# A change to a kernel

A Trainium2 kernel in raw Bass. Each change is traced through the code before it is run; then its result is given, and at the end why.

## The inputs

From the reference program:

~~~python
D_MODEL = 1024
BATCH = 1
SEQ = 512
DEPTH = 2
RMS_EPS = 1e-6
L2_EPS = 1e-6
CHUNK = 64
CONV_K = 4
GDN_HEADS = 4
GDN_DK = 128
GDN_DV = 128
HGRN_HEADS = 4
HGRN_DK = 128
HGRN_DV = 128
RET_HEADS = 4
RET_DK = D_MODEL // RET_HEADS
RET_DV = 2 * RET_DK
ROPE_BASE = 10000.0
N_GROUPS = 4
EXPERTS_PER_GROUP = 4
N_EXPERTS = N_GROUPS * EXPERTS_PER_GROUP
D_EXPERT = 256
TOP_K_INNER = 2
N_EVEN = (DEPTH + 1) // 2
N_ODD = DEPTH // 2
GDN_QK_W = GDN_HEADS * GDN_DK
GDN_V_W = GDN_HEADS * GDN_DV
GDN_CONV_W = 2 * GDN_QK_W + GDN_V_W
HGRN_K_W = HGRN_HEADS * HGRN_DK
HGRN_V_W = HGRN_HEADS * HGRN_DV
EVEN_SPLITS = (GDN_CONV_W, GDN_V_W, GDN_HEADS, GDN_HEADS, HGRN_K_W, HGRN_K_W, HGRN_V_W, HGRN_V_W)
EVEN_IN = sum(EVEN_SPLITS)
EVEN_MIX_W = GDN_V_W + HGRN_V_W
RET_QK_W = RET_HEADS * RET_DK
RET_V_W = RET_HEADS * RET_DV
ODD_SPLITS = (RET_QK_W, RET_QK_W, RET_V_W, RET_V_W)
ODD_IN = sum(ODD_SPLITS)
ODD_MIX_W = RET_V_W
kernel_name = 'hybrid_gdn_hgrn2_retnet_hmoe'
def setup_inputs(seed: int = 0) -> dict:
    key = jax.random.key(seed)
    ks = jax.random.split(key, 24)
    f32 = jnp.float32
    def normal(k, shape, scale):
        return scale * jax.random.normal(k, shape, f32)
    def gain(k, shape):
        return 1.0 + 0.02 * jax.random.normal(k, shape, f32)
    dt = jnp.exp(jax.random.uniform(ks[6], (N_EVEN, GDN_HEADS), f32, math.log(1e-3), math.log(1e-1)))
    return {
        'x': normal(ks[0], (BATCH, SEQ, D_MODEL), 1.0),
        'norm_mix_w': gain(ks[1], (DEPTH, D_MODEL)),
        'norm_ffn_w': gain(ks[2], (DEPTH, D_MODEL)),
        'even_w_in': normal(ks[3], (N_EVEN, D_MODEL, EVEN_IN), D_MODEL ** -0.5),
        'gdn_conv_w': normal(ks[4], (N_EVEN, CONV_K, GDN_CONV_W), CONV_K ** -0.5),
        'gdn_a_log': jnp.log(jax.random.uniform(ks[5], (N_EVEN, GDN_HEADS), f32, 1.0, 16.0)),
        'gdn_dt_bias': dt + jnp.log(-jnp.expm1(-dt)),
        'gdn_norm_w': gain(ks[7], (N_EVEN, GDN_DV)),
        'hgrn_lb_logits': normal(ks[8], (DEPTH + 1, HGRN_K_W), 0.1),
        'hgrn_norm_w': gain(ks[9], (N_EVEN, HGRN_DV)),
        'even_w_out': normal(ks[10], (N_EVEN, EVEN_MIX_W, D_MODEL), EVEN_MIX_W ** -0.5),
        'odd_w_in': normal(ks[11], (N_ODD, D_MODEL, ODD_IN), D_MODEL ** -0.5),
        'ret_norm_w': gain(ks[12], (N_ODD, RET_DV)),
        'odd_w_out': normal(ks[13], (N_ODD, ODD_MIX_W, D_MODEL), ODD_MIX_W ** -0.5),
        'router_c_w': normal(ks[14], (DEPTH, D_MODEL, N_GROUPS), D_MODEL ** -0.5),
        'router_c_b': normal(ks[15], (DEPTH, N_GROUPS), 0.01),
        'router_f_w': normal(ks[16], (DEPTH, D_MODEL, N_EXPERTS), D_MODEL ** -0.5),
        'router_f_b': normal(ks[17], (DEPTH, N_EXPERTS), 0.01),
        'moe_w_gate_up': normal(ks[18], (DEPTH, N_EXPERTS, D_MODEL, 2 * D_EXPERT), D_MODEL ** -0.5),
        'moe_w_down': normal(ks[19], (DEPTH, N_EXPERTS, D_EXPERT, D_MODEL), D_EXPERT ** -0.5),
        'final_norm_w': gain(ks[20], (D_MODEL,)),
    }
def setup_inputs(seed=0):
    import zlib
    import numpy as np
    out = dict(_drawn_inputs(seed))
    spreads = {}
    factors = {'hgrn_lb_logits': 8.0,
     'ret_norm_w': 4.38,
     'router_c_b': 4.778,
     'router_f_b': 4.415,
     'final_norm_w': 2.957}
    for name, (base, spread) in spreads.items():
        noise = np.random.default_rng([zlib.crc32(name.encode()), seed]).standard_normal(out[name].shape)
        drawn = base * np.exp(spread * noise) if base else spread * noise
        out[name] = jnp.asarray(drawn.astype(out[name].dtype))
    for name, factor in factors.items():
        out[name] = (out[name] * factor).astype(out[name].dtype)
    return out
~~~

## The kernel

This version passes the check below. Parts that the changes do not touch are left out, as marked.

~~~python
from contextlib import ExitStack
import concourse.bass as bass
from concourse import mybir
import numpy as np
F32 = mybir.dt.float32
F32R = mybir.dt.float32r
I32 = mybir.dt.int32
I8 = mybir.dt.int8
U32 = mybir.dt.uint32
ALU = mybir.AluOpType
ACT = mybir.ActivationFunctionType
AX = mybir.AxisListType
P = 128
SEQ = 512
DM = 1024
NT = SEQ // P
KD = DM // P
NH = 4
DK = 128
CH = 64
NC = SEQ // CH
RDV = 512
RDK = 256
NE = 16
NG = 4
EPG = 4
FE = 256
EPS = 1e-6
NRAW = 6
NSPL = 4
SLOT_TILES = NE + 7
EMPTY = 4096.0
LEVELS = (32, 16, 8, 4, 2, 1)
EVEN_COL = {"q": 0, "k": 512, "v": 1024, "z": 1536, "hq": 2056, "hf": 2568, "hi": 3080, "hg": 3592}
BLOCKS = [("even_in", n, EVEN_COL[n]) for n in ("q", "k", "v", "hf", "hq", "hi", "z", "hg")]
BLOCKS += [("even_out", 0, 0), ("even_out", 0, 512)]
for pair in range(2):
    BLOCKS += [("odd_in", ("rq", pair), 512 * pair), ("odd_in", ("rk", pair), 1024 + 512 * pair),
               ("odd_in", ("rv", 2 * pair), 2048 + 1024 * pair), ("odd_in", ("rv", 2 * pair + 1), 2560 + 1024 * pair),
               ("odd_in", ("rg", 2 * pair), 4096 + 1024 * pair), ("odd_in", ("rg", 2 * pair + 1), 4608 + 1024 * pair)]
BLOCKS += [("odd_out", kh, c) for kh in range(2) for c in (0, 512)]
MOE_AT = (10, 26)
MOE_PIECE = (4 * 10, 4 * 26 + 6 * NE)
NPIECE = 4 * len(BLOCKS) + 12 * NE
def first_piece(db):
    return 4 * db + (6 * NE if db >= MOE_AT[0] else 0)
def rot_index(db):
    return [b for b, (_, w, _) in enumerate(BLOCKS) if isinstance(w, tuple) and w[0] in ("rq", "rk")].index(db)
def evac_engine(db):
    return "dve" if BLOCKS[db][0].endswith("out") else "act"
def evac_count(db, t):
    return 4 * sum(evac_engine(b) == evac_engine(db) for b in range(db)) + t + 1
def lo_by_dve(i):
    return any(m + 4 <= i < m + 6 * NE for m in MOE_PIECE)
def lo_count(i):
    return sum(lo_by_dve(j) == lo_by_dve(i) for j in range(i + 1)) + 4 * lo_by_dve(i)
def schedule():
    s = [("norm", 0), ("consts",)]
    def block(db, side=((), (), (), ())):
        for kp in range(4):
            s.append(("piece", db, kp))
            s.extend(side[kp])
        s.append(("evac", db))
    block(0)
    s.append(("ba",))
# ... lines 66 to 73 stand in the diff
            s.append(("gdn_inverse", T // 2))
    for c in range(NC):
        s.append(("scan", c))
        if c == 0:
            s.append(("evac", 3))
        s.append(("piece", 4 + c // 4, c % 4))
        if c < 4:
            s.append(("fcum", c))
        if c == 3:
            s.append(("evac", 4))
    s += [("evac", 5), ("hdiag",), ("piece", 6, 0)]
    for n in range(len(LEVELS)):
        s.append(("hlevel", n))
        if n < 2:
            s.append(("onorm", 0, (2 * n, 2 * n + 1)))
        if n == 2:
            s.append(("piece", 6, 3))
        if n in (2, 3):
            s += [("evac_gate", 6, 2 * n - 4), ("evac_gate", 6, 2 * n - 3)]
        if n < 2:
            s.append(("piece", 6, n + 1))
        if n > 2:
            s.append(("piece", 7, n - 3))
    s += [("hstate",), ("piece", 7, 3)]
    for T in range(NT + 1):
        if T < NT:
            s += [("hscan", 2 * T), ("hscan", 2 * T + 1)]
        if T > 0:
            s += [("onorm", 1, (T - 1,)), ("evac_gate", 7, T - 1)]
        if T > 1:
            s.append(("yT", 0, 0, (T - 2,)))
    s.append(("yT", 0, 0, (NT - 1,)))
    block(8)
    block(9)
    s.append(("norm", 1))
    s.append(("moe", 0))
    s.append(("norm", 2))
    for pair in range(2):
        b = 10 + 6 * pair
        h0, h1 = 2 * pair, 2 * pair + 1
        block(b)
        block(b + 1)
        block(b + 2)
        block(b + 3, ((), [("score", h0)], [("ro", h0)], ()))
        block(b + 4, ((), [("score", h1)], (), ()))
        s.append(("ro", h1))
        block(b + 5)
    for kh in range(2):
        s.append(("yT", 1, kh, tuple(range(NT))))
        block(22 + 2 * kh)
        block(23 + 2 * kh)
    s.append(("norm", 3))
    s.append(("moe", 1))
    s.append(("norm", 4))
    return s
def side_tiles(step):
# ... lines 130 to 143 left out
    if k == "gates":
        return [("gc", "dve")]
    if k == "l2":
        return [((n, T), "act" if n == "qb" else "dve") for T in range(NT) for n in ("qb", "kb")]
    if k == "gdn_decay":
        T = step[1]
# ... lines 150 to 155 left out
        for T in Ts:
# ... lines 157 to 162 left out
        for T in Ts:
            out += [(("X", 3, T), "dve"), (("XT", 3, T), "dve")]
        for T in Ts:
            out += [(("B", T), "act"), (("BT", T), "act")]
        for T in Ts:
            out += [(("B2", T), "act")]
        for T in Ts:
            out += [(("N2", T), "dve")]
        for T in Ts:
            out += [(("IT", T), "act")]
        for T in Ts:
# ... lines 174 to 199 left out
def build(nc, a, out):
    ctx = ExitStack()
    with ctx:
# ... lines 203 to 224 left out
        S = sb("state", [P, 512])
# ... lines 226 to 233 left out
        ps = ctx.enter_context(nc.psum_tensor("ps", [P, 8, 512], F32))
        def reg(off, n):
            return ar[:, off:off + n]
        def v3(ap, k):
            return ap.rearrange("p (k n) -> p k n", k=k)
# ... lines 239 to 245 left out
        gc = small[:, 108:124]
        egc = small[:, 124:140]
        bege = small[:, 140:156]
        kde = small[:, 156:172]
# ... lines 250 to 253 left out
        rn = small[:, 244:276]
# ... lines 255 to 264 left out
        KT, VT = (v3(reg(2048 * n, 2048), 4) for n in (3, 4))
        AT0 = v3(reg(4096, 2048), 4)
        Y0 = v3(reg(10240, 4096), 4)
# ... lines 268 to 272 left out
        PA = [v3(reg(14336 + 1024 * n, 1024), 2) for n in range(8)] + \
# ... lines 274 to 311 left out
        def s_(name):
            if name not in SEM:
                SEM[name] = sem(name)
            return SEM[name]
# ... lines 316 to 387 left out
        def bc_h(ap, n=P):
            return ap.unsqueeze(2).broadcast_to([ap.shape[0], 4, n])
        def bc_m(ap, n=4):
            return ap.unsqueeze(1).broadcast_to([ap.shape[0], n, ap.shape[1]])
        def cols(T, w=P):
            return slice(T * w, T * w + w)
# ... lines 394 to 506 left out
        def _(pool):
            L = Line(pool, "pool")
            def lo(i):
# ... lines 510 to 513 left out
                pool.tensor_tensor(wl[:, i % NSPL, :, :], raw[:, i % NRAW, :, :], wh[:, i % NSPL, :, :].bitcast(F32),
                                   ALU.subtract).then_inc(lo_pool, 1)
# ... lines 516 to 567 left out
                        gather_ahead(it + 1, par)
                        pool.wait_ge(G, it * 4 + (32 * l + 2 * par + 3))
                        carry()
                        gather_now(it, par)
                        if par == 1 or not isinstance(it, int):
                            free_last(it, par)
                        scatter(it, par, it * 4 + (32 * l + 2 * par + 4))
                two_experts(0)
                with pool.Fori(1, NE // 2 - 1) as it:
                    two_experts(it)
                for par in range(2):
                    free_last(NE // 2 - 1, par)
                    scatter(NE // 2 - 1, par, 32 * l + 31 + par)
                free_last(NE // 2, 0)
                for q in range(2):
                    pool.wait_ge(s_(f"xg_loaded{q}"), 144 * (l + 1))
                pool.nop().then_inc(s_(f"ov_stored{l}"), 1)
                n = overflow_flag(pool, l)
                with pool.If(n > 0):
                    with pool.Fori(0, 7) as j:
                        pool.tensor_copy(cur[:, 0:1], idx[:, 0, bass.ds(j + NE, 1)].bitcast(U32)).then_inc(s_(f"ov_cur{l}"), 1)
                        pool.wait_ge(s_(f"ov_cur{l}"), j * 2 + 1)
                        pool.wait_ge(s_(f"ov_stored{l}"), j + 1)
                        carry()
                        pool.indirect_dma_start(out=xg[:, 0, :], out_offset=None, in_=hs_dram[l],
                                                in_offset=bass.IndirectOffsetOnAxis(ap=cur[:, 0:1], axis=0),
                                                bounds_check=last_row, oob_is_err=False).then_inc(s_(f"ov_x{l}"), 16)
                        pool.tensor_copy(cur[:, 2:3], idx[:, 1, bass.ds(j + NE, 1)].bitcast(U32)).then_inc(s_(f"ov_cur{l}"), 1)
                        pool.wait_ge(s_(f"ov_cur{l}"), j * 2 + 2)
                        pool.wait_ge(s_(f"ov_y{l}"), j * 2 + 2)
                        carry()
                        pool.indirect_dma_start(out=y2_dram[l], out_offset=bass.IndirectOffsetOnAxis(ap=cur[:, 2:3], axis=0),
                                                in_=ysb[:, 0, :], in_offset=None,
                                                bounds_check=last_pair_row, oob_is_err=False).then_inc(s_(f"ov_ydma{l}"), 16)
                        pool.wait_ge(s_(f"ov_ydma{l}"), j * 16 + 16)
                        pool.nop().then_inc(s_(f"ov_stored{l}"), 1)
                pool.nop().then_inc(s_("y_all_stored"), 1)
            pool.memset(mhalf, -0.5).then_inc(L.own, 1)
            L.n[L.own.name] = 1
            pool.wait_ge(L.own, 1)
            for _ in range(2):
                pool.nop().then_inc(s_("ysb_free"), 1)
            for step in SCHEDULE:
                if step[0] == "piece":
                    lo(first_piece(step[1]) + step[2] + 3)
                elif step[0] == "norm":
                    for T in range(NT):
                        pool.wait_ge(s_("norm_ss"), 4 * step[1] + T + 1)
                        L(pool.tensor_scalar(ms[:, T:T + 1], ss[:, T:T + 1], EPS, None, ALU.add))
                        pool.tensor_tensor(rs[:, T:T + 1], ms[:, T:T + 1], mhalf[:, 0:1], ALU.pow).then_inc(s_("norm_r"), 1)
# ... lines 618 to 623 stand in the diff
                    rsqrt(ors[:, 4 * Ts[0]:4 * Ts[0] + 4 * n], oss[:, 4 * Ts[0]:4 * Ts[0] + 4 * n], 4 * n, s_("o_ms"),
                          onorm_count(w, Ts), s_("o_r"))
                elif step[0] == "evac" and BLOCKS[step[1]][1] and isinstance(BLOCKS[step[1]][1], tuple) and BLOCKS[step[1]][1][0] == "rg":
                    h = BLOCKS[step[1]][1][1]
                    rsqrt(ors[:, 0:4], oss[:, 0:4], 4, s_("ro_ms"), h + 1, s_("ro_r"))
                elif step[0] == "moe":
                    lo(MOE_PIECE[step[1]] + 3)
                    moe(step[1])
        @block.scalar
        def _(act):
            A = Line(act, "act")
            dense_reads = [0]
            def hi(i):
                if i >= NPIECE:
                    return
                act.wait_ge(raw_loaded[i % NRAW], 16 * (i // NRAW + 1))
                wait_spl_free(act, i)
                act.activation(wh[:, i % NSPL, :, :], raw[:, i % NRAW, :, :], ACT.Copy).then_inc(hi_done, 1)
            def dense_tile(db, t):
                act.wait_ge(dense_ready, 4 * db + t + 1)
                return ps[:, t, :]
            def load_consts():
                act.dma_start(wb(0), NORM_W[0].rearrange("(a n) -> a n", a=1).broadcast_to([P, DM])).then_inc(s_("wb_loaded"), 16)
                ld = s_("consts_loaded")
                dm = [(ident[:, :], a["c_ident"]), (U[:, :], a["c_U"]), (m16[:, :], a["c_m16"]), (moff[:, :], a["c_moff"]),
                      (lv_raw, a["c_lv"]), (resetm[:, :], a["c_reset"]),
                      (raw_vec[0:48, :], a["gdn_conv_w"][0].rearrange("j (g p) -> (j g) p", p=P)),
                      (raw_vec[48:60, :], a["hgrn_lb_logits"].rearrange("r (h p) -> (r h) p", p=P)),
                      (dtb, a["gdn_dt_bias"].broadcast_to([P, 4])), (alog, a["gdn_a_log"].broadcast_to([P, 4])),
                      (gnw[:, :], a["gdn_norm_w"].broadcast_to([P, P])), (hnw[:, :], a["hgrn_norm_w"].broadcast_to([P, P])),
                      (wba_raw, a["even_w_in"][0].rearrange("(p k) c -> p k c", k=KD)[:, :, 2048:2056])]
                for dst, src in dm:
                    act.dma_start(dst, src).then_inc(ld, 16)
            def consts():
                act.wait_ge(s_("consts_loaded"), 16 * 13)
                A(act.activation(wba_h[:, :, :], wba_raw, ACT.Copy), s_("wba_hi"))
                act.wait_ge(s_("lb_args"), 1)
                A(act.activation(lbt[:, 0:12], lbt[:, 0:12], ACT.Exp), s_("lb_exp"))
            def norm(n):
                if n in (1, 3):
                    load_wb(n)
                for T in range(NT):
                    act.wait_ge(*x_ready(n, T))
                    A(act.activation(squares(n), X[:, T, :], ACT.Square, scale=DM ** -0.5, accum_out=ss[:, T:T + 1]), s_("norm_ss"))
                if n == 4:
                    return
                for T in range(NT):
                    if n in (1, 3):
                        act.wait_ge(s_("h_ready"), 4 * n + T + 1)
                        act.dma_start(hs_dram[n // 2].rearrange("(T p) d -> T p d", p=P)[T], htok(n)[:, T % 2, :])\
                            .then_inc(s_(f"h_stored{T % 2}"), 16)
                    for g in range(2):
                        name = ("hT", n, T, g)
                        tile_is_ready(act, name)
                        src = v3(tile(name), 4)
                        if n in (1, 3):
                            A.read(act.activation(hTf[:, 4 * g:4 * g + 4, cols(T)], src, ACT.Copy), name)
                        else:
                            A(act.activation(HTH[:, 4 * g:4 * g + 4, cols(T)], src, ACT.Copy), s_("hT_hi_made"))
                    if n in (0, 2) and T == 2:
                        for i in range(3):
                            hi(first_piece(0 if n == 0 else MOE_AT[0]) + i)
            def load_wb(n):
                act.dma_start(wb(n), NORM_W[n].rearrange("(a n) -> a n", a=1).broadcast_to([P, DM])).then_inc(s_("wb_loaded"), 16)
            def yT(l, kh, Ts):
                act.wait_ge(dense_ready, 4 * {(0, 0): 8, (1, 0): 22, (1, 1): 24}[l, kh])
                for T in Ts:
                    for g in range(2):
                        name = ("yT", l, kh, T, g)
                        tile_is_ready(act, name)
                        A(act.activation(HTH[:, 4 * g:4 * g + 4, cols(T)], v3(tile(name), 4), ACT.Copy), s_("hT_hi_made"))
            def gates_act():
                act.wait_ge(s_("z_ready"), 1)
                A(act.activation(esp, esp, ACT.Exp, scale=-1.0), s_("gate_exp"))
                A(act.activation(alog, alog, ACT.Exp), s_("gate_exp"))
                A(act.activation(beta, beta, ACT.Tanh, scale=0.5), s_("gate_exp"))
                act.wait_ge(s_("sp_ready"), 1)
                A(act.activation(spt, spt, ACT.Ln), s_("gate_exp"))
                tile_is_read(act, "gc")
                A(act.activation(egc, gc, ACT.Exp), s_("egc_ready"))
            def tok(nm, T):
                name = ("tok", nm, T)
                tile_is_ready(act, name)
                dst = {"q": Y0[:, T, 0:512], "k": KT[:, T, :], "v": VT[:, T, :]}[nm]
                if nm == "v":
                    A.read(act.activation(dst, tile(name), ACT.Copy), name)
                    return
                A(act.activation(dst, tile(name), ACT.Copy))
                n = (nm == "k") * 4 + T
                if n >= 2:
                    act.wait_ge(s_("sq_reduced"), n - 1)
                A.read(act.activation(sqt[:, n % 2, :], tile(name), ACT.Square), name)
            def l2():
                for T in range(NT):
                    tile_is_ready(act, ("qb", T))
                    A.read(act.activation(QF[:, :, cols(T)], v3(tile(("qb", T)), 4), ACT.Copy), ("qb", T))
# ... lines 720 to 729 stand in the diff
            def gdn_inverse(pr):
                Ts = (2 * pr, 2 * pr + 1)
                def copy(name, dst, after=None):
                    tile_is_ready(act, name)
                    if after is not None:
                        tile_is_ready(act, after)
                    A.read(act.activation(dst, tile(name), ACT.Copy), name)
                for T in Ts:
                    copy(("P2", T), PA[5][:, T % 2, :])
                    copy(("P2T", T), PA[6][:, T % 2, :])
                for r in (1, 2):
                    for T in Ts:
                        last = ("P", r, T) if r == 1 else ("PT", r, T)
                        copy(("PT", r, T), PA[6][:, T % 2, :], last)
                        if r == 1:
                            copy(("P", r, T), PA[5][:, T % 2, :])
                for T in Ts:
                    copy(("B", T), PA[5][:, T % 2, :])
                    copy(("BT", T), PA[6][:, T % 2, :])
                for T in Ts:
                    copy(("B2", T), PA[4][:, T % 2, :])
                for T in Ts:
                    copy(("IT", T), PA[8][:, T % 2, :])
                for T in Ts:
                    copy(("u", T), VT[:, T, :])
                    tile_is_ready(act, ("wT", T))
                    A.read(act.activation(KF[:, :, cols(T)], v3(tile(("wT", T)), 4), ACT.Copy), ("wT", T))
            def scan_out(nm, c, c0):
                T, r = c // 2, slice(64 * (c % 2), 64 * (c % 2) + 64)
                tile_is_ready(act, (nm, c))
                A.read(act.activation(Y0[r, T, c0:c0 + 512], tile((nm, c))[r, :], ACT.Copy, scale=DK ** -0.5), (nm, c))
            def onorm(w, Ts):
                act.wait_ge(s_("scan_done"), 1)
                for T in Ts:
                    n = 8 + 4 * w + T
                    act.wait_ge(s_("sq_reduced"), n - 1)
                    A(act.activation(onsq[:, T % 2, :], Y0[:, T, 512 * w:512 * w + 512], ACT.Square), s_("o_sq"))
            def hgrn(step):
                n = {"hdiag": 0, "hlevel": step[1] + 1 if len(step) > 1 else 0}.get(step[0])
                if n is not None:
                    act.wait_ge(s_("lv_args"), n + 1)
                    A(act.activation(LE, LE, ACT.Exp), s_("lv_exp"))
                else:
                    act.wait_ge(s_("hk_decayed"), 1)
                    A(act.activation(LE, HB.rearrange("p h t -> p (h t)"), ACT.Exp), s_("lv_exp"))
                    for T in range(NT):
                        tile_is_ready(act, ("kd", T))
                        A.read(act.activation(KDT[:, T, :], tile(("kd", T)), ACT.Copy), ("kd", T))
            def fcum(t):
                act.wait_ge(s_("f_ready"), t + 1)
                A(act.activation(HQ[:, t, :], HB[:, t, :], ACT.Ln), s_("lf_ready"))
            def evac(db, ts_=tuple(range(4))):
# ... lines 782 to 795 left out
                elif which == "hf":
                    for t in range(4):
                        src = dense_tile(db, t)
                        A(act.activation(HK[:, t, :], src, ACT.Tanh, scale=0.5), rd)
# ... lines 800 to 845 left out
            def moe(l):
                m = MOE_PIECE[l]
                act.wait_ge(s_("r_cexp"), l + 1)
                A(act.activation(r_a, r_a, ACT.Exp), s_("r_exp"))
                act.wait_ge(s_("r_eexp"), l + 1)
                A(act.activation(ed, ed, ACT.Exp), s_("r_exp"))
# ... lines 852 to 917 left out
            for step in SCHEDULE:
# ... lines 919 to 943 left out
                elif k == "l2":
                    l2()
# ... lines 946 to 979 left out
        def _(dve):
            D = Line(dve, "dve")
            tt, ts, stt = dve.tensor_tensor, dve.tensor_scalar, dve.scalar_tensor_tensor
            def consts():
# ... lines 984 to 990 left out
                D(tt(v3(lbt[:, 0:12], 3), v3(lb3, 3), bc_m(lbs[:, 0:4], 3), ALU.subtract), s_("lb_args"))
# ... lines 992 to 996 left out
                D(ts(c1, lbs[:, 8:12], -0.5, 0.5, ALU.mult, ALU.add))
                D(tt(c2, lbs[:, 8:12], c1, ALU.add))
                dve.wait_ge(s_("wba_hi"), 1)
                D(tt(wba_l[:, :, :], wba_raw, wba_h[:, :, :].bitcast(F32), ALU.subtract), s_("wba_lo"))
# ... lines 1001 to 1008 left out
                    combine(moe_l, 1)
                dve.wait_ge(s_("wb_loaded"), 16 * (n + 1))
                for T in range(NT):
                    if T >= 2:
                        if n < 4:
                            tile_is_ready(dve, ("hT", n, T - 2, 1))
                        if n in (1, 3):
                            dve.wait_ge(s_(f"h_stored{T % 2}"), 32 * (n // 2) + 16)
                        if n == 4:
                            dve.wait_ge(s_(f"out_stored{T % 2}"), 16)
                    dve.wait_ge(s_("norm_r"), 4 * n + T + 1)
                    D(stt(htok(n)[:, T % 2, :], X[:, T, :], rs[:, T:T + 1], wb(n), ALU.mult, ALU.mult), s_("h_ready"))
                    if moe_l is not None and T + 2 < NT:
                        combine(moe_l, T + 2)
                    if n in (0, 2) and T >= 1:
                        lo_tiles(("hT", n, T - 1), T - 1)
                if n in (0, 2):
                    lo_tiles(("hT", n, 3), 3)
            his = [0]
            def lo_tiles(name, T):
                for g in range(2):
                    his[0] += 1
                    dve.wait_ge(s_("hT_hi_made"), his[0])
                    nm = name + (g,)
                    D.read(tt(HTL[:, 4 * g:4 * g + 4, cols(T)], v3(tile(nm), 4), HTH[:, 4 * g:4 * g + 4, cols(T)].bitcast(F32),
                              ALU.subtract), nm)
            def gate_inputs():
                tile_is_ready(dve, "ba_tok")
                D.read(dve.tensor_copy(ba, v3(tile("ba_tok")[:, 0:32], 4)), "ba_tok")
                D(tt(v3(zsp, 4), ba[:, :, 4:8], bc_m(dtb), ALU.add))
                D(ts(spt, zsp, -1.0, None, ALU.mult))
                D(tt(esp, zsp, spt, ALU.max))
                D(dve.tensor_copy(v3(beta, 4), ba[:, :, 0:4]), s_("z_ready"))
            def gates():
                dve.wait_ge(s_("gate_exp"), 3)
                D(ts(spt, esp, 1.0, None, ALU.add), s_("sp_ready"))
                D(ts(beta, beta, 0.5, 0.5, ALU.mult, ALU.add))
                dve.wait_ge(s_("gate_exp"), 4)
                D(stt(spt, zsp, 0.0, spt, ALU.max, ALU.add))
                D(stt(v3(gg, 4), v3(spt, 4), -1.0, bc_m(alog), ALU.mult, ALU.mult), s_("g_ready"))
                tile_is_ready(dve, "gc")
                D.read(dve.tensor_copy(gc, tile("gc")[:, 0:16]), "gc")
                dve.wait_ge(s_("egc_ready"), 1)
                D(tt(bege, beta, egc, ALU.mult))
            def tok(nm, T):
                if nm == "v":
                    return
                tile_is_read(dve, ("tok", nm, T))
                n = 4 * (nm == "k") + T
                D(dve.tensor_reduce(ssn[:, 4 * n:4 * n + 4], v3(sqt[:, n % 2, :], 4), AX.X, ALU.add), s_("sq_reduced"))
            def l2():
# ... lines 1060 to 1067 stand in the diff
            def gdn_decay(T):
                q = T % 2
# ... lines 1070 to 1086 stand in the diff
                for c in range(2):
                    D(dve.tensor_copy(egl[:, 2 * T + c, :], v3(PA[2][:, q, :], 4)[:, :, 64 * c + 63]))
                D(tt(QF[:, :, cols(T)], QF[:, :, cols(T)], v3(PA[2][:, q, :], 4), ALU.mult))
                D(tt(v3(PA[7][:, q, :], 4), bc_m(ident[:, :]), v3(PA[0][:, q, :], 4), ALU.subtract))
            def gdn_x1(T):
                q = T % 2
                h4 = slice(4 * T, 4 * T + 4)
                tile_is_read(dve, ("DT", T))
                D(tt(v3(PA[8][:, q, :], 4), bc_m(ident[:, :]), v3(PA[4][:, q, :], 4), ALU.subtract), s_("x1_ready"))
                D(tt(v3(PA[9][:, q, :], 4), v3(VT[:, T, :], 4), bc_h(beta[:, h4]), ALU.mult))
                D(tt(v3(PA[10][:, q, :], 4), v3(KT[:, T, :], 4), bc_h(bege[:, h4]), ALU.mult))
                D(tt(v3(KT[:, T, :], 4), v3(KT[:, T, :], 4), bc_h(kde[:, h4]), ALU.mult), s_("vk_ready"))
            def gdn_inverse(pr):
                Ts = (2 * pr, 2 * pr + 1)
                for r in (1, 2, 3):
                    for T in Ts:
                        q = T % 2
                        tile_is_ready(dve, ("XT", r, T))
                        D.read(tt(PA[7][:, q, :], PA[7][:, q, :], tile(("X", r, T)), ALU.add), ("X", r, T))
                        D.read(tt(PA[8][:, q, :], PA[8][:, q, :], tile(("XT", r, T)), ALU.add), ("XT", r, T))
                for T in Ts:
                    tile_is_read(dve, ("BT", T))
                    D(tt(v3(PA[0][:, T % 2, :], 4), bc_m(ident[:, :]), v3(PA[6][:, T % 2, :], 4), ALU.subtract), s_("n1_ready"))
                for T in Ts:
                    tile_is_ready(dve, ("N2", T))
                    D.read(tt(PA[1][:, T % 2, :], PA[0][:, T % 2, :], tile(("N2", T)), ALU.add), ("N2", T))
            def scan(c):
                T, r = c // 2, slice(64 * (c % 2), 64 * (c % 2) + 64)
                tile_is_read(dve, ("u", T))
                tile_is_ready(dve, ("sv", c))
                D.read(tt(vnew[r, :], VT[r, T, :], tile(("sv", c))[r, :], ALU.subtract), ("sv", c))
                D(tt(v3(Stmp[:, :], 4), v3(S[:, :], 4), bc_h(egl[:, c, :]), ALU.mult))
                tile_is_ready(dve, ("ss", c))
                D.read(tt(S[:, :], Stmp[:, :], tile(("ss", c)), ALU.add), ("ss", c))
                if c == NC - 1:
                    D(dve.memset(S[:, :], 0.0), s_("scan_done"))
            def onorm(w, Ts):
                for T in Ts:
                    dve.wait_ge(s_("o_sq"), 4 * w + T + 1)
                    D(dve.tensor_reduce(oss[:, 4 * T:4 * T + 4], v3(onsq[:, T % 2, :], 4), AX.X, ALU.add), s_("sq_reduced"))
                a_, b_ = 4 * Ts[0], 4 * Ts[-1] + 4
                D(ts(oss[:, a_:b_], oss[:, a_:b_], 1.0 / DK, EPS, ALU.mult, ALU.add), s_("o_ms"))
                dve.wait_ge(s_("o_r"), onorm_count(w, Ts))
                for T in Ts:
                    y = v3(Y0[:, T, 512 * w:512 * w + 512], 4)
                    D(tt(y, y, bc_h(ors[:, 4 * T:4 * T + 4]), ALU.mult))
            HBf = HB.rearrange("p h t -> p (h t)")
            HQf = HQ.rearrange("p h t -> p (h t)")
            HKf = HK.rearrange("p h t -> p (h t)")
            def halves(ap, s):
                return ap.rearrange("p (b s) -> p b s", s=2 * s)
            def level_args(n):
                if n == len(LEVELS):
                    b = halves(HBf, CH // 2)
                    D(tt(halves(LE, CH // 2), b[:, :, CH - 1:CH].broadcast_to([P, 2048 // CH, CH]), b, ALU.subtract), s_("lv_args"))
# ... lines 1142 to 1145 left out
                D(tt(e[:, :, 0:s], ref, b[:, :, 0:s], ALU.subtract))
                D(tt(e[:, :, s:2 * s], b[:, :, s:2 * s], ref, ALU.subtract), s_("lv_args"))
# ... lines 1148 to 1169 left out
            def hscan(c):
                D(tt(v3(Stmp[:, :], 4), v3(S[:, :], 4), bc_h(v3(LE, 4)[:, :, CH * c + CH - 1]), ALU.mult))
# ... lines 1172 to 1178 left out
            def evac(db, ts_=tuple(range(4))):
                kind, which, c0 = BLOCKS[db]
                if which in ("q", "k", "v") :
                    dst = {"q": QF, "k": KF, "v": VF}[which]
                    for t in range(4):
# ... lines 1184 to 1187 left out
                        D(ts(o, c, w[3], None, ALU.mult))
# ... lines 1189 to 1192 left out
                elif which == "hf":
                    for t in range(4):
                        dense_read_by_act(db, t)
                        D(ts(HB[:, t, :], HK[:, t, :], c1[:, t:t + 1], c2[:, t:t + 1], ALU.mult, ALU.add), s_("f_ready"))
                        D(ts(HK[:, t, :], HB[:, t, :], -1.0, 1.0, ALU.mult, ALU.add))
                elif which in ("z", "hg"):
                    wgt = gnw if which == "z" else hnw
                    w = int(which == "hg")
                    for t in ts_:
                        dense_read_by_act(db, t)
                        z = zt[:, t % 2, :]
                        y = Y0[:, t, 512 * w:512 * w + 512]
                        D(tt(v3(z, 4), v3(z, 4), bc_m(wgt[:, :]), ALU.mult))
                        D(tt(y, y, z, ALU.mult), s_("z_used"))
                elif kind == "odd_in" and which[0] in ("rq", "rk"):
                    dst = RQ if which[0] == "rq" else RK
                    dve.wait_ge(s_("ret_consts"), 48)
                    for hh in range(2):
# ... lines 1211 to 1213 left out
                        D(tt(dst[:, hh, 0, :], dst[:, hh, 0, :], rprod, ALU.subtract))
# ... lines 1215 to 1238 left out
            def ro(h):
                tile_is_read(dve, ("ro", h, NT - 1))
                D(ts(oss[:, 0:4], oss[:, 0:4], 1.0 / RDV, EPS, ALU.mult, ALU.add), s_("ro_ms"))
            def pick_first(dst, eq):
                D(tt(eq, eq, bc_m(first4), ALU.mult))
                D(dve.tensor_reduce(mx2, eq, AX.X, ALU.max))
                D(tt(dst, eq, bc_h(mx2, 4), ALU.is_equal))
            def route(l):
# ... lines 1247 to 1253 left out
                D(ts(lgT, ps[0:20, 3, :], lgb, None, ALU.add), s_("r_lgT"))
# ... lines 1255 to 1258 left out
                D(tt(r_b, c, bc_h(mx, 4), ALU.is_equal))
                D(tt(r_a, c, bc_h(mx, 4), ALU.subtract), s_("r_cexp"))
# ... lines 1261 to 1264 left out
                D(tt(r_b, fs, bc_h(mx, 4), ALU.is_equal))
# ... lines 1266 to 1268 left out
                D(tt(r_b, fs, bc_h(ed, 4), ALU.is_equal))
                pick_first(m2, r_b)
                D(tt(ed, ed, mx, ALU.subtract), s_("r_eexp"))
# ... lines 1272 to 1281 left out
                D(ts(mx, ed, 1.0, None, ALU.add))
# ... lines 1283 to 1289 left out
                D(ts(ovc, ncnt, 128.0, None, ALU.is_gt))
# ... lines 1291 to 1293 left out
                D(tt(ovt, ovi, ovc, ALU.subtract))
                D(ts(ovt, ovt, 128.0, 128.0 * NE - 128.0, ALU.mult, ALU.add))
                D(tt(ovt, ovt, offs16, ALU.subtract))
                D(ts(tmp64, slotv, 128.0, None, ALU.is_ge))
# ... lines 1298 to 1304 left out
                D(ts(sA_i, slots_u, 7, None, ALU.logical_shift_right))
                D(ts(sB_i, slots_u, P - 1, None, ALU.bitwise_and))
# ... lines 1307 to 1313 left out
                D(ts(eidf[:, 0:7], eidf[:, 0:7], float(NE - 1), None, ALU.min))
# ... lines 1315 to 1317 left out
                D(ts(idx[:, 1, :], ps[:, 7, 0:SLOT_TILES], EMPTY, None, ALU.add))
                D(ts(idx[:, 0, :], idx[:, 1, :], 1, None, ALU.logical_shift_right), s_("rows_known"))
            def xT_lo(l, e, par):
                for g in range(2):
                    dve.wait_ge(s_("xT_hi"), e * 2 + (32 * l + g + 1))
                    tt(HTL[:, 2 * par + g, :], ps[:, 4 + g, :], HTH[:, 2 * par + g, :].bitcast(F32), ALU.subtract).then_inc(s_("xT_lo"), 1)
            def moe(l):
                m = MOE_PIECE[l]
                route(l)
                def lo_in(n, it=0):
                    dve.wait_ge(hi_done, it * 12 + (n + 1))
                    tt(wl[:, n % NSPL, :, :], raw[:, n % NRAW, :, :], wh[:, n % NSPL, :, :].bitcast(F32),
                       ALU.subtract).then_inc(lo_dve, 1)
# ... lines 1331 to 1339 left out
                def expert(it, par):
# ... lines 1341 to 1344 left out
                    tt(HTL[:, 4 + par, 0:256], ps[:, 6, 0:256], HTH[:, 4 + par, 0:256].bitcast(F32), ALU.subtract)\
# ... lines 1346 to 1367 left out
            for step in SCHEDULE:
# ... lines 1369 to 1382 left out
                elif k == "l2":
                    l2()
# ... lines 1385 to 1414 left out
        def _(pe):
# ... lines 1416 to 1424 left out
            def four(name, f):
                t = open_tile(name)
                for h in range(NH):
# ... lines 1428 to 1448 left out
            def yT(l, kh, Ts):
                for T in Ts:
# ... lines 1451 to 1454 left out
                    for g in range(2):
                        t = open_tile(("yT", l, kh, T, g))
                        for j in range(4):
                            c = (4 * g + j) * P
                            src = Y0[:, T, c:c + P] if l == 0 else Y1[:, T, kh * DM + c:kh * DM + c + P]
                            ins = tr(t[:, cols(j)], src, ident[:, :])
                        done(ins)
            def ba_product():
                tile_is_read(pe, ("hT", 0, NT - 1, 1))
                pe.wait_ge(s_("wba_lo"), 1)
                t = open_tile("ba")
                for k in range(KD):
                    ins = mm3(t[0:8, :], wba_h[:, k, :], wba_l[:, k, :], HTH[:, k, :], HTL[:, k, :], k == 0, k == KD - 1)
                done(ins)
            def ba_by_token():
                tile_is_read(pe, "ba")
                t = open_tile("ba_tok")
                for T in range(NT):
                    ins = tr(t[:, 8 * T:8 * T + 8], baT[:, cols(T)], ident[0:8, 0:8])
                done(ins)
            def hT_ready(db):
                last = {0: ("hT", 0), 8: ("yT", 0, 0), 10: ("hT", 2), 22: ("yT", 1, 0), 24: ("yT", 1, 1)}.get(db)
                if last:
                    tile_is_read(pe, last + (NT - 1, 1))
            def piece(db, kp):
                i = first_piece(db) + kp
                sl = i % NSPL
                kind, which, _c = BLOCKS[db]
                if kp == 0:
                    hT_ready(db)
                pe.wait_ge(hi_done, i + 1)
                wait_lo(pe, i)
                feature = which in ("q", "k", "v", "hf", "hq") or (kind == "odd_in" and which[0] in ("rq", "rk"))
                for t in range(NT):
                    if kp == 0 and db > 0:
                        pe.wait_ge(dense_read[evac_engine(db - 1)], evac_count(db - 1, t))
                    for k2 in range(2):
                        k = 2 * kp + k2
                        first, last = kp == 0 and k2 == 0, kp == 3 and k2 == 1
                        if feature:
                            c = cols(t) if kind == "even_in" else slice(256 * (t // 2) + t % 2, 256 * (t // 2 + 1), 2)
                            ins = mm3(ps[:, t, :], wh[:, sl, k2, c], wl[:, sl, k2, c], HTH[:, k, :], HTL[:, k, :], first, last)
                        else:
                            ins = mm3(ps[:, t, :], HTH[:, k, cols(t)], HTL[:, k, cols(t)], wh[:, sl, k2, :], wl[:, sl, k2, :], first, last)
                    if kp == 3:
                        ins.then_inc(dense_ready, 1)
                if kp < 3:
                    ins.then_inc(piece_used, 1)
            def tok(nm, T):
                src, n = {"q": (QF, 4), "k": (KF, 8), "v": (VF, 12)}[nm]
                pe.wait_ge(s_("conv_silu"), n)
                four(("tok", nm, T), lambda o, h: tr(o, src[:, h, cols(T)], ident[:, :]))
            def gates():
                pe.wait_ge(s_("g_ready"), 1)
# ... lines 1509 to 1516 stand in the diff
                tile_is_read(pe, ("kb", T))
                four(("Gb", T), lambda o, h: mm(o, gg[:, 4 * T + h:4 * T + h + 1].broadcast_to([P, P]), U[:, :], start=True, stop=True))
                four(("KK", T), lambda o, h: mm(o, KF[:, h, cols(T)], KF[:, h, cols(T)], start=True, stop=True))
                four(("KQ", T), lambda o, h: mm(o, KF[:, h, cols(T)], QF[:, h, cols(T)], start=True, stop=True))
            def gdn_x1(T):
                pe.wait_ge(s_("m16_ready"), T + 1)
                four(("DT", T), lambda o, h: tr(o, PA[0][:, T % 2, cols(h)], ident[:, :]))
            def gdn_inverse(pr):
                Ts = (2 * pr, 2 * pr + 1)
                def prod(name, T, lh, rh):
                    q = T % 2
                    four(name, lambda o, h: mm(o, PA[lh][:, q, cols(h)], PA[rh][:, q, cols(h)], start=True, stop=True))
                for T in Ts:
                    tile_is_read(pe, ("DT", T))
                    prod(("P2", T), T, 4, 0)
                    prod(("P2T", T), T, 0, 4)
                for r in (1, 2, 3):
                    for T in Ts:
                        if r == 1:
                            pe.wait_ge(s_("x1_ready"), T + 1)
                            tile_is_read(pe, ("P2T", T))
                        else:
                            tile_is_read(pe, ("XT", r - 1, T))
                            tile_is_read(pe, ("P", 1, T) if r == 2 else ("PT", 2, T))
                        prod(("X", r, T), T, 6, 7)
                        prod(("XT", r, T), T, 7, 6)
                        if r < 3:
                            prod(("PT", r, T), T, 5, 6)
                        if r == 1:
                            prod(("P", r, T), T, 6, 5)
                for T in Ts:
                    tile_is_read(pe, ("XT", 3, T))
                    prod(("B", T), T, 8, 3)
                    prod(("BT", T), T, 3, 8)
                for T in Ts:
                    tile_is_read(pe, ("BT", T))
                    prod(("B2", T), T, 6, 5)
                for T in Ts:
                    tile_is_read(pe, ("B2", T))
                    pe.wait_ge(s_("n1_ready"), T + 1)
                    prod(("N2", T), T, 4, 0)
                for T in Ts:
                    tile_is_read(pe, ("N2", T))
                    prod(("IT", T), T, 7, 1)
                for T in Ts:
                    tile_is_read(pe, ("IT", T))
                    pe.wait_ge(s_("vk_ready"), T + 1)
                    prod(("u", T), T, 8, 9)
                    prod(("wT", T), T, 10, 8)
            def scan(c):
# ... lines 1567 to 1573 left out
                for h in range(NH):
# ... lines 1575 to 1578 left out
                for h in range(NH):
# ... lines 1580 to 1583 left out
                for h in range(NH):
                    ins = mm(t[:, cols(h)], KT[r, T, cols(h)], vnew[r, cols(h)], start=True, stop=True)
# ... lines 1586 to 1601 left out
            def hscan(c):
# ... lines 1603 to 1610 left out
                for h in range(NH):
# ... lines 1612 to 1615 left out
                for h in range(NH):
# ... lines 1617 to 1735 left out
            for step in SCHEDULE:
# ... lines 1737 to 1751 left out
                elif k == "l2":
                    l2()
# ... lines 1754 to 1773 left out
def shape_constants():
# ... lines 1775 to 1782 left out
    T, j = np.arange(NT), np.arange(2)
# ... lines 1784 to 1790 left out
    lg = np.log(1.0 - 2.0 ** (-5.0 - np.arange(NH)))
# ... lines 1792 to 1813 left out
~~~

## The check

Each version is built for the chip and then run in the instruction-level simulator with its race detector on. The run must end, and the outputs must be finite and agree with the reference within bounds. A version can fail by a data race, a semaphore race, a deadlock, NaN or inf, wrong values, a read of memory that it has not written, or a refusal by the build. The simulator fills memory that was never written with NaN and refuses most reads of bytes that still belong to an earlier tile. The race detector takes semaphore waits and drains, with what follows from them, as order. Queue order serves between TensorE's matmuls and transposes, except in the row-tile case below; on another engine it does not order a compute instruction's write after an earlier compute instruction's read, whatever the distance. It also counts as data races, when nothing orders them, two engines on one PSUM bank and 32-partition quadrant, reads included; two matmuls from different row tiles of one tiling mode into one bank and quadrant; and two Pool instructions in which different Q7 cores both read or both write the same 16 partitions, the cores being counted from each operand's start partition. A wait on an engine's compute instruction covers its earlier compute instructions. Most reads of SBUF or PSUM bytes last written under another tensor's name are refused, padding included.

## Change 1, to the kernel above

~~~diff
--- before.py
+++ after.py
@@ -66,8 +66,9 @@
     block(1)
     s.append(("ba_tok",))
     block(2, ([("tok", "q", T) for T in range(NT)], (), [("gates",)] + [("tok", "k", T) for T in range(NT)], ()))
+    evac_v = s.pop()
+    s += [("l2",), evac_v]
     s.extend(("tok", "v", T) for T in range(NT))
-    s.append(("l2",))
     for T in range(NT):
         s += [("gdn_decay", T), ("piece", 3, T), ("gdn_x1", T)]
         if T % 2:
@@ -618,6 +619,10 @@
                     first_lo(step[1])
                 elif step[0] == "l2":
                     rsqrt(rn, ssn, 32, s_("l2_ms"), 1, s_("l2_r"))
+                    pool.wait_ge(s_("l2_r"), 1)
+                    for T in range(NT):
+                        k = v3(KT[:, T, :], 4)
+                        pool.tensor_tensor(k, k, bc_h(rn[:, 16 + 4 * T:20 + 4 * T]), ALU.mult).then_inc(s_("k_normed"), 1)
                 elif step[0] == "onorm":
                     w, Ts = step[1:]
                     n = len(Ts)
@@ -720,10 +725,11 @@
             def gdn_decay(T):
                 q = T % 2
                 act.wait_ge(s_("g_args"), T + 1)
+                A(act.activation(PA[0][:, q, :], PA[0][:, q, :], ACT.Exp, scale=-1.0), s_("decays"))
+                A(act.activation(PA[1][:, q, :], PA[1][:, q, :], ACT.Exp))
                 A.read(act.activation(PA[2][:, q, :], tile(("Gb", T)), ACT.Exp), ("Gb", T))
-                A(act.activation(PA[0][:, q, :], PA[0][:, q, :], ACT.Exp, scale=-1.0))
-                A(act.activation(PA[1][:, q, :], PA[1][:, q, :], ACT.Exp))
-                A(act.activation(kde[:, 4 * T:4 * T + 4], kde[:, 4 * T:4 * T + 4], ACT.Exp), s_("decays"))
+                act.wait_ge(s_("kd_args"), T + 1)
+                A(act.activation(kde[:, 4 * T:4 * T + 4], kde[:, 4 * T:4 * T + 4], ACT.Exp), s_("more_decays"))
             def gdn_x1(T):
                 tile_is_ready(act, ("DT", T))
                 A.read(act.activation(PA[4][:, T % 2, :], tile(("DT", T)), ACT.Copy), ("DT", T))
@@ -1060,8 +1066,7 @@
                 D(ts(ssn, ssn, EPS, None, ALU.add), s_("l2_ms"))
                 dve.wait_ge(s_("l2_r"), 1)
                 for T in range(NT):
-                    D(tt(v3(Y0[:, T, 0:512], 4), v3(Y0[:, T, 0:512], 4), bc_h(rn[:, 4 * T:4 * T + 4]), ALU.mult), s_("qk_normed"))
-                    D(tt(v3(KT[:, T, :], 4), v3(KT[:, T, :], 4), bc_h(rn[:, 16 + 4 * T:20 + 4 * T]), ALU.mult), s_("qk_normed"))
+                    D(tt(v3(Y0[:, T, 0:512], 4), v3(Y0[:, T, 0:512], 4), bc_h(rn[:, 4 * T:4 * T + 4]), ALU.mult), s_("q_normed"))
                 for T in range(NT):
                     tile_is_ready(dve, ("kb", T))
                     D.read(dve.tensor_copy(KF[:, :, cols(T)], v3(tile(("kb", T)), 4)), ("kb", T))
@@ -1070,17 +1075,18 @@
                 h4 = slice(4 * T, 4 * T + 4)
                 gb = tile(("Gb", T))
                 tile_is_ready(dve, ("Gb", T))
-                for h in range(NH):
-                    D(ts(PA[0][:, q, cols(h)], gb[:, cols(h)], gc[:, 4 * T + h:4 * T + h + 1], 0.0, ALU.subtract, ALU.max))
-                    D(ts(PA[1][:, q, cols(h)], gb[:, cols(h)], gc[:, 4 * T + h:4 * T + h + 1], 0.0, ALU.subtract, ALU.min))
+                D(tt(v3(PA[1][:, q, :], 4), v3(gb, 4), bc_h(gc[:, h4]), ALU.subtract))
+                D(ts(PA[0][:, q, :], PA[1][:, q, :], 0.0, None, ALU.max))
+                D(ts(PA[1][:, q, :], PA[1][:, q, :], 0.0, None, ALU.min), s_("g_args"))
                 D(tt(kde[0:64, h4], v3(gb, 4)[0:64, :, 63], gc[0:64, h4], ALU.subtract))
-                D(tt(kde[64:128, h4], v3(gb, 4)[64:128, :, 127], gc[64:128, h4], ALU.subtract), s_("g_args"))
+                D(tt(kde[64:128, h4], v3(gb, 4)[64:128, :, 127], gc[64:128, h4], ALU.subtract), s_("kd_args"))
                 dve.wait_ge(s_("decays"), T + 1)
                 D(tt(v3(PA[0][:, q, :], 4), v3(PA[0][:, q, :], 4), bc_h(beta[:, h4]), ALU.mult))
                 tile_is_ready(dve, ("KK", T))
                 D.read(tt(PA[3][:, q, :], tile(("KK", T)), PA[0][:, q, :], ALU.mult), ("KK", T))
                 D(tt(v3(PA[0][:, q, :], 4), v3(PA[3][:, q, :], 4), bc_m(m16[:, :]), ALU.mult), s_("m16_ready"))
                 D(tt(v3(PA[3][:, q, :], 4), v3(PA[3][:, q, :], 4), bc_m(moff[:, :]), ALU.mult))
+                dve.wait_ge(s_("more_decays"), T + 1)
                 D(tt(v3(PA[1][:, q, :], 4), v3(PA[1][:, q, :], 4), bc_m(U[:, :]), ALU.mult))
                 tile_is_ready(dve, ("KQ", T))
                 D.read(tt(AT0[:, T, :], tile(("KQ", T)), PA[1][:, q, :], ALU.mult), ("KQ", T))
@@ -1509,8 +1515,9 @@
                 done(mm(open_tile("gc")[:, 0:16], U[:, :], gg, start=True, stop=True))
             def l2():
                 for T in range(NT):
-                    pe.wait_ge(s_("qk_normed"), 2 * T + 2)
+                    pe.wait_ge(s_("q_normed"), T + 1)
                     four(("qb", T), lambda o, h: tr(o, Y0[:, T, cols(h)], ident[:, :]))
+                    pe.wait_ge(s_("k_normed"), T + 1)
                     four(("kb", T), lambda o, h: tr(o, KT[:, T, cols(h)], ident[:, :]))
             def gdn_decay(T):
                 tile_is_read(pe, ("qb", T))
~~~

### Trace

1. The diff, hunk by hunk.
- Schedule: the order becomes `l2`, `("evac", 2)`, then `("tok", "v", T)`. Before, it was evac 2, tok v, l2. This moves the side tiles `qb` and `kb` ahead of the tok v tiles.
- Pool l2: a wait on `l2_r` 1, then four in-place multiplies of `KT[:, T, :]` by `rn[:, 16+4T:20+4T]`, each raising the new `k_normed`.
- ACT gdn_decay: `decays` now rises after the PA[0] Exp. The PA[1] Exp, the read of PSUM tile `("Gb", T)` and the kde Exp follow, with the new `kd_args` wait and `more_decays`.
- DVE l2: only q is scaled, and `qk_normed` becomes `q_normed`.
- DVE gdn_decay: eight tensor_scalar ops become three wide ops. `g_args` rises at the min, `kd_args` after the kde reads of `gb`, and `more_decays` is waited on before PA[1] is used.
- PE l2: waits `q_normed` T+1 and `k_normed` T+1.

2. Schedule pop. `block` ends with `s.append(("evac", db))`, so `s.pop()` returns `("evac", 2)`. Block 2 is `v`. The l2 step needs `ssn`, which tok q and tok k produce inside block 2 at kp 0 and kp 2, both earlier. `tok v` on PE waits `conv_silu` 12 and still follows evac 2. Piece 3,0 waits `dense_read` of block 2 and also comes later. Can l2 wait on evac 2? PE l2 waits `q_normed` and `k_normed`, which need only `l2_r`, and that needs `l2_ms` from DVE l2. Pool, ACT, DVE and PE walk the same SCHEDULE, and no printed wait points forward. The side-tile slot rotation and the evac bodies (lines 782 to 795, 1184 to 1192) are left out. This includes whatever buffer the conv uses next to QF and KF.

3. Pool scaling of KT. KT[:, T, :] is written by ACT `A(act.activation(dst, tile(name), ACT.Copy))`, followed by `A.read(... Square), name)`. DVE tok waits `tile_is_read(dve, ("tok", nm, T))`, which covers the earlier Copy because a wait on an engine's compute instruction covers its earlier compute instructions. DVE then raises `l2_ms`, and the Pool rsqrt waits on it. So the KT writes are ordered before Pool. `rn` is written by Pool itself, and `pool.wait_ge(s_("l2_r"), 1)` orders that write before the reads. All operands are fp32 SBUF starting at partition 0, so each Q7 core keeps its own 16 partitions across the four instructions, and no PSUM operand appears. `k_normed` runs 1, 2, 3, 4. PE waits 1 at T=0 and 4 at T=3, matching. DVE reads `rn[:, 0:16]` while Pool reads `rn[:, 16:32]`, which are reads only.

4. Later users of KT. DVE `gdn_x1` reads and rewrites `KT[:, T, :]`. Previously DVE's own queue scaled it. The chain is now Pool `k_normed` T+1, then PE transposes `("kb", T)`, then DVE `tile_is_ready(dve, ("kb", T))` in l2, which precedes gdn_x1 on DVE. That wait also orders the in-place write after the PE read. `q_normed` counts 1 to 4 against PE waits T+1, so the counts agree.

5. Values in gdn_decay. PA[1] = gb − gc, PA[0] = max(PA[1], 0), PA[1] = min(PA[1], 0), which equals the old per-head result. `bc_h(gc[:, h4])` has shape [128, 4, 128], like `v3(gb, 4)`, and only one input lies in PSUM. The min overwrites PA[1] after the max read it on the same engine. Both go through `D(...)`, whose class `Line` is left out. Its use on Pool (`L(...)` followed directly by a dependent op) suggests self-waits, but the lines are not printed.

6. New semaphores. For T=0: `g_args` 1, `decays` 1, `kd_args` 1, `more_decays` 1. For T=3 each reaches 4, with one increment per T from one engine. Is there a cycle? DVE raises `g_args` and `kd_args` before `dve.wait_ge(s_("decays"), T + 1)`. ACT needs only those two, so both engines advance. DVE scales PA[0] after `decays`. It touches PA[1], PA[2] and, in gdn_x1, kde only after `more_decays`, which rises on the last ACT instruction and covers the PA[1] and PA[2] Exps. ACT's PA[0] and PA[1] Exps follow `g_args`, which now rises after both are written. The SBUF side is ordered.

7. The PSUM tile `("Gb", T)`. It is 512 fp32 columns, one whole bank over all four quadrants. The DVE reads are:
- `tt(v3(PA[1]...), v3(gb, 4), bc_h(gc...), ALU.subtract)`, before `g_args`;
- `tt(kde[0:64, h4], v3(gb, 4)[0:64, :, 63], ...)`, quadrants 0 and 1;
- `tt(kde[64:128, h4], v3(gb, 4)[64:128, :, 127], ...), s_("kd_args")`, quadrants 2 and 3.

The ACT read is `A.read(act.activation(PA[2][:, q, :], tile(("Gb", T)), ACT.Exp), ("Gb", T))`, over all 128 partitions. In the old code `g_args` rose on the last kde read, so ACT read the bank after every DVE read. Is the ACT read still ordered after the two kde reads?

8. Run T=0. DVE issues subtract, max, min (`g_args` = 1), then the two kde reads of `gb`. ACT passes `act.wait_ge(s_("g_args"), 1)`, runs two Exps on SBUF, then reads `Gb`. The only wait on DVE in `gdn_decay` before that read is `g_args`, which covers DVE up to the min and no further. `act.wait_ge(s_("kd_args"), T + 1)` stands one line after the read. In the other direction, DVE waits on nothing from ACT between the min and the kde reads, since its first such wait is `decays`, afterwards. The per-engine `Line` objects carry their own semaphore, and ACT's reads in other functions get their cross-engine waits from explicit `tile_is_ready` calls, so no printed line supplies one here. The two ACT Exps make the kde reads likely to finish first in time, but that is not an order. The Trainium skill, page "PSUM — Partial Sum Buffer", states that ScalarE and VectorE on one bank and quadrant collide, reads against reads included, and the check counts this as a race. The pair is unordered at T=0 and again at T=1, 2 and 3.

9. Release of `Gb`. ACT's `A.read` marks the tile as read. That mark formerly implied that all DVE reads were done. It now covers only the first subtract. When PE reopens that bank it waits for this mark, so its write is not ordered by it after the kde reads. Whether other waits cover that depends on the slot rotation, which is left out. This would be a second race, met later.

10. Weighing. The schedule move, the Pool scaling and the new counts close on printed lines, with the evac bodies unseen. The unordered ACT read and DVE kde reads of the `("Gb", 0)` bank exist on every schedule, because no wait joins them in either direction. That pair comes first, at the first gdn_decay. The early release of the bank is possible and later. The forecast is a data race on PSUM reported by the detector.

Verdict before the run: it fails with a data race (chance of passing: 5 in 100).

### Result

The version failed with a data race.

~~~text
PsumBankConflict: PSUM bank conflict (core 0): Activation READ(ps) and the earlier DVE READ(ps) both use PSUM bank 4, partitions 0-31, and nothing orders them: the earlier instruction is DVE instruction #106 and engine Activation is only synchronized with DVE instructions through #105.
Prior Instruction I-3710 : DVE TensorTensor wait:S[g_args]>=1 out=[dt.float32@small_set+156:[[420, 64], [1, 4]]] in=[dt.float32@ps_set+2111:[[4096, 64], [128, 4]], dt.float32@small_set+108:[[420, 64], [1, 4]]] op=AluOpType.subtract  update:S[dve_line]++1
Current Instruction I-1816 : ACT Activation wait:S[act_line]>=9 out=[dt.float32@arena_set+16384:[[22528, 128], [1, 512]]] in=[dt.float32@ps_set+2048:[[4096, 128], [1, 512]], 0, 1, 0] func=ActivationFunctionType.Exp  update:S[tile_read_act]++1
~~~

## Trying a fix

Step 8 found it: instruction #106 is the kde subtract of partitions 0-63 (offset 2111, bank 4), while ACT's `g_args` wait covers DVE only through #105, the min. The `kd_args` wait must precede ACT's `Gb` read, which also cures step 9's early release.

~~~diff
--- before.py
+++ after.py
@@ -728,6 +728,6 @@
                 A(act.activation(PA[0][:, q, :], PA[0][:, q, :], ACT.Exp, scale=-1.0), s_("decays"))
                 A(act.activation(PA[1][:, q, :], PA[1][:, q, :], ACT.Exp))
+                act.wait_ge(s_("kd_args"), T + 1)
                 A.read(act.activation(PA[2][:, q, :], tile(("Gb", T)), ACT.Exp), ("Gb", T))
-                act.wait_ge(s_("kd_args"), T + 1)
                 A(act.activation(kde[:, 4 * T:4 * T + 4], kde[:, 4 * T:4 * T + 4], ACT.Exp), s_("more_decays"))
             def gdn_x1(T):
~~~

`kd_args` rises on the second kde subtract, so its wait covers all three DVE reads of `Gb` before ACT touches the bank, and ACT's read mark then covers them for PE. DVE raises `kd_args` before waiting on `decays`, so no cycle arises, and the counts stay T + 1. The remaining risk is a later fault in the moved l2 step or the Pool scaling of `KT`, where the left-out evac bodies matter; the printed orders there close, so passing is likely. Chance of passing: 88 in 100.

The patched version passed the check.

The two versions differ only in the place of the `kd_args` wait, so the pass bears out that the missing order between the `Gb` readers was the reported fault; the patched version was not run on a chip. The patch cures the fault and keeps every part of the change. It gives up only the overlap of the PA[2] Exp with the two kde subtracts; the PA[0] and PA[1] Exps may still run beside them. The forecast's doubt about the evac bodies rested on left-out lines.

## Why change 1 failed

Two engines on one PSUM bank and quadrant collide, reads against reads included: the message, the check and the Trainium skill, page "PSUM — Partial Sum Buffer", all give this rule. Before the change `g_args` rose on the last kde read, so ACT's wait on it ordered both kde reads before ACT's read of `Gb`. By that page a chip raises `PSUM_COLLISION` if the reads meet in time, and colliding readers mostly get wrong data.

The trace in hindsight. The forecast was right, by the real cause. Steps 7 and 8 decided it, and both hold. Steps 2, 5 and 9 rested on left-out lines, as did step 8's remark on `Line`. I-3710's wait on `g_args` shows the self-wait that step 5 guessed. The pass of the patched version, which keeps the schedule move and the Pool scaling, settles the doubts of steps 2 and 5 for the check only. Step 9's early release of `Gb` was not reported; the patched version lacks it, since ACT's read mark now follows `kd_args`.

To carry over. When a semaphore increment is moved earlier or split in two, list every access that now follows the increment and that the old wait covered. Where one conflicts with another engine's access, some other wait must order the two, in either direction. In PSUM any two engines' accesses to one bank and quadrant conflict, reads included.
